# A change to a kernel

A Trainium2 kernel in raw Bass. Each change is traced through the code before it is run; then its result is given, and at the end why.

## The inputs

From the reference program:

~~~python
D_MODEL = 1024
BATCH = 1
SEQ = 1024
DEPTH = 1
CHUNK = 64
Q_BLOCK = 128
A_HEADS = 8
A_HEAD_DIM = 64
B_Q_HEADS = 16
B_KV_HEADS = 2
B_GROUP = B_Q_HEADS // B_KV_HEADS
B_HEAD_DIM = 64
WINDOW = 128
WINDOW_CHUNKS = WINDOW // CHUNK
NUM_BUCKETS = 32
MAX_DISTANCE = 128
TOTAL_HEADS = A_HEADS + B_Q_HEADS
D_FF = 4 * D_MODEL
DEEPNORM_ALPHA = (2 * DEPTH) ** 0.25
DEEPNORM_BETA = (8 * DEPTH) ** -0.25
LN_EPS = 1e-5
NEG_INF = -1e30
A_QK_WIDTH = A_HEADS * 2 * A_HEAD_DIM
A_V_WIDTH = A_HEADS * 2 * A_HEAD_DIM
B_Q_WIDTH = B_Q_HEADS * B_HEAD_DIM
B_KV_WIDTH = B_KV_HEADS * B_HEAD_DIM
IN_WIDTH = 2 * A_QK_WIDTH + A_V_WIDTH + B_Q_WIDTH + 2 * B_KV_WIDTH + 2 * D_MODEL
kernel_name = 'hybrid_diffattn_swa_sink_gated_deepnorm'
_drawn_inputs = setup_inputs
def setup_inputs(seed: int = 0) -> dict:
    key = jax.random.key(seed)
    ks = jax.random.split(key, 24)
    nrm = jax.random.normal
    f_in = D_MODEL ** -0.5
    col_scale = jnp.concatenate([
        jnp.ones((2 * A_QK_WIDTH,)), jnp.full((A_V_WIDTH,), DEEPNORM_BETA),
        jnp.ones((B_Q_WIDTH + B_KV_WIDTH,)), jnp.full((B_KV_WIDTH,), DEEPNORM_BETA),
        jnp.ones((2 * D_MODEL,))]) * f_in
    return {
        'x': nrm(ks[0], (BATCH, SEQ, D_MODEL)),
        'ln_in_g': 1.0 + 0.02 * nrm(ks[1], (D_MODEL,)),
        'ln_in_b': 0.02 * nrm(ks[2], (D_MODEL,)),
        'rel_bias': 0.5 * nrm(ks[3], (NUM_BUCKETS, TOTAL_HEADS)),
        'w_in': nrm(ks[4], (DEPTH, D_MODEL, IN_WIDTH)) * col_scale,
        'lambda_q1': 0.1 * nrm(ks[5], (DEPTH, A_HEAD_DIM)),
        'lambda_k1': 0.1 * nrm(ks[6], (DEPTH, A_HEAD_DIM)),
        'lambda_q2': 0.1 * nrm(ks[7], (DEPTH, A_HEAD_DIM)),
        'lambda_k2': 0.1 * nrm(ks[8], (DEPTH, A_HEAD_DIM)),
        'subln_g': 1.0 + 0.02 * nrm(ks[9], (DEPTH, 2 * A_HEAD_DIM)),
        'sinks': 0.5 * nrm(ks[10], (DEPTH, B_Q_HEADS)),
        'w_branch_a': nrm(ks[11], (DEPTH, A_V_WIDTH, D_MODEL)) * (DEEPNORM_BETA * A_V_WIDTH ** -0.5),
        'w_branch_b': nrm(ks[12], (DEPTH, B_Q_WIDTH, D_MODEL)) * (DEEPNORM_BETA * B_Q_WIDTH ** -0.5),
        'w_out': nrm(ks[13], (DEPTH, D_MODEL, D_MODEL)) * (DEEPNORM_BETA * f_in),
        'ln1_g': 1.0 + 0.02 * nrm(ks[14], (DEPTH, D_MODEL)),
        'ln1_b': 0.02 * nrm(ks[15], (DEPTH, D_MODEL)),
        'w_ff1': nrm(ks[16], (DEPTH, D_MODEL, D_FF)) * (DEEPNORM_BETA * f_in),
        'w_ff2': nrm(ks[17], (DEPTH, D_FF, D_MODEL)) * (DEEPNORM_BETA * D_FF ** -0.5),
        'ln2_g': 1.0 + 0.02 * nrm(ks[18], (DEPTH, D_MODEL)),
        'ln2_b': 0.02 * nrm(ks[19], (DEPTH, D_MODEL)),
    }
def setup_inputs(seed=0):
    import zlib
    import numpy as np
    out = dict(_drawn_inputs(seed))
    spreads = {}
    factors = {'lambda_q1': 200.0,
     'lambda_k1': 5.041,
     'lambda_q2': 7.362,
     'lambda_k2': 8.0,
     'subln_g': 26.971,
     'sinks': 200.0,
     'w_branch_b': 14.882,
     'ln1_g': 7.881,
     'ln1_b': 7.885,
     'ln2_g': 24.738,
     'ln2_b': 24.024}
    for name, (base, spread) in spreads.items():
        noise = np.random.default_rng([zlib.crc32(name.encode()), seed]).standard_normal(out[name].shape)
        drawn = base * np.exp(spread * noise) if base else spread * noise
        out[name] = __import__('jax').numpy.asarray(drawn.astype(out[name].dtype))
    for name, factor in factors.items():
        out[name] = (out[name] * factor).astype(out[name].dtype)
    return out
~~~

## The kernel

This version passes the check below. Parts that the changes do not touch are left out, as marked.

~~~python
import math
from contextlib import ExitStack
import numpy as np
import concourse.bass as bass
from concourse import mybir
F32 = mybir.dt.float32
F32R = mybir.dt.float32r
ALU = mybir.AluOpType
ACT = mybir.ActivationFunctionType
P = 128
SEQ = 1024
DM = 1024
KT = DM // P
NT = SEQ // P
HALF = 512
CHUNK = 64
HD = 64
A_HEADS = 8
# ... lines 19 to 23 left out
ALPHA = 2.0 ** 0.25
# ... lines 25 to 27 left out
SCALE = HD ** -0.5
LINE = 384
NEAR = 255
Q_A, K_A, V_A, Q_B, K_B, V_B, G_A, G_B = 0, 1024, 2048, 3072, 4096, 4224, 4352, 5376
TILES = ([(k, h) for h in range(A_HEADS) for k in ("qa", "ka", "va")]
# ... lines 33 to 35 left out
TILE = {t: n for n, t in enumerate(TILES)}
FF0 = TILE[("ff", 0)]
# ... lines 38 to 42 left out
FIRST = 3
ORDER = [(_n, _half) for _half in range(2) for _n in range(FIRST)]
for _n, (_kind, _i) in enumerate(TILES):
    if _n < FIRST:
# ... lines 47 to 52 left out
LAST = [max(POS[(_n, 0)], POS[(_n, 1)]) for _n in range(len(TILES))]
B_GROUP = POS[(TILE[("qb", 0)], 1)]
def freed(kind_by_act, group):
    return sum((TILES[ORDER[g][0]][0] in FREED_BY_ACT) == kind_by_act for g in range(group + 1))
def count_of(kinds, group):
    return sum(TILES[ORDER[g][0]][0] in kinds for g in range(group + 1))
MLP_FREED = freed(False, 2 * FF0 - 1)
# ... lines 60 to 89 left out
def program(nc, x, ln_in_g, ln_in_b, rel_bias, w_in, lambda_q1, lambda_k1, lambda_q2, lambda_k2, subln_g, sinks,
# ... lines 91 to 96 left out
    with ExitStack() as ctx:
        def sb(name, shape, dt=F32):
            return ctx.enter_context(nc.sbuf_tensor(name, shape, dt))
        def sem(name):
            return ctx.enter_context(nc.semaphore(name))
# ... lines 102 to 104 left out
        hT = [sb("hT_hi", [P, KT, SEQ], F32R), sb("hT_lo", [P, KT, SEQ], F32R)]
# ... lines 106 to 108 left out
        w_raw = sb("w_raw", [P, KT, P])
        w = [sb("w_hi", [P, 2, KT, P], F32R), sb("w_lo", [P, 2, KT, P], F32R)]
        o_buf = sb("o_buf", [P, DM])
        bias_b_buf = sb("bias_b_buf", [P, DM])
        bias_b = [t[:, 0:768].rearrange("p (j m k) -> p j m k", j=2, m=2) for t in (bias_b_buf, o_buf)]
        ident = sb("ident", [P, P])
        small = sb("small", [P, 260])
        unused = sb("unused", [P, P])
        k_b = [t[:, 2, :] for t in y]
        ROWS = (slice(0, HD), slice(HD, P))
        q_odd = [nc.alloc_sbuf_tensor_at(f"q_odd{i}", [P, 2, SEQ], F32R, offset=y_at + (4 * KT + 2 + 2 * i) * SEQ * 4) for i in range(2)]
        q_a = [[[t[:, m, :] for t in pair] for m in range(2)] for pair in (y, q_odd)]
        k_a = [[t[:, 2 + slot, :] for t in y] for slot in range(2)]
        w_third = [y[1][:, 4 + part, :].rearrange("p (t c) -> p t c", t=KT) for part in range(2)]
        v_a = y[0][:, 4:6, :].rearrange("p s (t r e) -> p (s t) r e", r=2, e=P)
        v_main = [t[:, 4:6, :].rearrange("p s k -> p (s k)")[:, 0:NT * 192].rearrange("p (t c) -> p t c", t=NT) for t in y]
        v_side = [t[:, 7, :].rearrange("p (t c) -> p t c", t=NT) for t in y]
        pT = [[t.rearrange("p (t q) -> p t q", q=P) for t in (s[:, r, :] for r in range(2))] for s in (y[1][:, 4:6, :], p_more)]
        pT_b = [[t[:, slot, 0:768] for t in y] for slot in (3, 6)]
        q_b = [t[:, 0:2, :].rearrange("p h (j q) -> p h j q", j=2) for t in y]
        s_b = mix[:, 0:2, :].rearrange("p s k -> p (s k)")[:, 0:1568].rearrange("p (s c k) -> p s c k", s=2, c=4)
        p_b = mix[:, 2:4, 0:768]
        o_sum = o_buf[:, 0:512].rearrange("p (s e) -> p s e", s=2)
        o_rows = o_buf[:, 512:1024].rearrange("p (s e) -> p s e", s=4)
        s_a = mix[:, 0:4, :].rearrange("p (s m) k -> p s m k", m=2)
        vT = aux[0][:, 0, :]
# ... lines 135 to 137 left out
        line_sb = mix[0:A_HEADS + B_HEADS, 2, 0:LINE]
        gb_rows = mix[0:2 * KT, 2, HALF:HALF + P]
        gb_cols = small[:, 224:224 + 2 * KT]
        h_full = mix[:, 0:2, :].rearrange("p s (j q) -> p (s j) q", j=2)
        onehot = mix[0:BUCKETS, 3, 0:LINE]
        table = mix[0:BUCKETS, 3, 512:512 + A_HEADS + B_HEADS]
        lam_rows = mix[:, 3, 600:600 + 4 * HD].rearrange("p (n d) -> p n d", n=4)
        ln_late = [o_buf[:, :], bias_b_buf[:, :]]
        y_full = [nc.alloc_sbuf_tensor_at(f"y_full{i}", [P, KT, SEQ], F32, offset=y_at + i * KT * SEQ * 4) for i in range(2)]
        (u, w2), (u_full, w2_full) = (
# ... lines 148 to 153 stand in the diff
                   [mix[:, 2 + t // 2, t % 2 * HALF:(t % 2 + 1) * HALF] for t in range(QUARTER)],
                   [res[:, 4 + t, HALF:DM] for t in range(QUARTER)],
                   [res[:, 4 + t, 0:HALF] for t in range(QUARTER)],
                   [mix[:, t // 2, t % 2 * HALF:(t % 2 + 1) * HALF] for t in range(QUARTER)],
                   [res[:, t, 0:HALF] for t in range(QUARTER)],
                   [res[:, t, HALF:DM] for t in range(QUARTER)]]
        eps = small[:, 0:1]
        neg_lam = small[:, 1:2]
        sub_g = small[:, 2:3]
        lam_e = small[:, 4:8]
# ... lines 164 to 178 left out
        GEMM, SC, TR, PV = banks[0:2], banks[2:5], banks[5:7], banks[7]
        TURN = TR + SC[1:3]
        RING = [banks[2], banks[3], banks[4], banks[7]]
        RING8 = RING + [banks[5], banks[6], banks[0], banks[1]]
        ln_in_loaded = sem("ln_in_loaded")
        table_loaded = sem("table_loaded")
        gb_loaded = sem("gb_loaded")
        gb_turned = sem("gb_turned")
        h_turned = sem("h_turned")
        h_hi = sem("h_hi")
# ... lines 189 to 194 stand in the diff
        ln_in_scaled = sem("ln_in_scaled")
        y_freed = sem("y_freed")
        const_loaded = sem("const_loaded")
        x_loaded = [sem(f"x_loaded{t}") for t in range(NT)]
        raw_loaded = sem("raw_loaded")
        w_hi_done = sem("w_hi_done")
        w_lo_done = sem("w_lo_done")
        gemm_done = sem("gemm_done")
        freed_act = sem("freed_act")
# ... lines 204 to 261 left out
        u_hi = sem("u_hi")
        u_lo = sem("u_lo")
        lam_act = sem("lam_act")
        lam_dve = sem("lam_dve")
        eps_ready = sem("eps_ready")
        dve_chain = sem("dve_chain")
        stored = sem("stored")
        y_norm = sem("y_norm")
        sq_done = sem("sq_done")
        mean_ready = sem("mean_ready")
# ... lines 272 to 277 stand in the diff
            by_pool = n in WO_POOL
            return wo_lo[0 if by_pool else 1], sum((m in WO_POOL) == by_pool for m in WO_ORDER[:WO_ORDER.index(n) + 1])
        def w_source(kind, n):
            cols = {"qa": Q_A, "ka": K_A, "va": V_A, "kb": K_B, "vb": V_B, "ga": G_A, "gb": G_B}
            if kind == "qb":
                src = w_in[0].rearrange("(t p) c -> p t c", p=P)
                return [(w_raw[:, :, g * HD:(g + 1) * HD],
                         src[:, :, Q_B + (n + 8 * g) * HD:Q_B + (n + 8 * g + 1) * HD]) for g in range(2)]
            if kind == "mb":
                return [(w_raw[g * HD:(g + 1) * HD, :, :],
                         w_branch_b[0, g * HALF:(g + 1) * HALF, n * P:(n + 1) * P].rearrange("(t p) c -> p t c", p=HD))
                        for g in range(2)]
            if kind in cols:
                src = w_in[0, :, cols[kind] + n * P:cols[kind] + (n + 1) * P]
            elif kind == "ma":
                src = w_branch_a[0, :, n * P:(n + 1) * P]
# ... lines 294 to 300 stand in the diff
        def probs_tiles(batch):
            kind = batch[0]
            if kind == "pa":
                _, h, i, b = batch
                return [(n, s_a[:, i % 2, 0, (4 * b + n) * P:(4 * b + n + 1) * P]) for n in range(min(4, i + 1 - 4 * b))]
            if kind == "pb":
                _, s, b = batch
                if b == 0:
                    return [(2 * m + j, p_b[:, s % 2, (2 * j + m) * P:(2 * j + m + 1) * P]) for m in range(2) for j in range(2)]
                return [(j, p_b[:, s % 2, HALF + j * P:HALF + (j + 1) * P]) for j in range(2)]
# ... lines 311 to 313 left out
            src = vT
            return [(n, src[:, (4 * batch[2] + n) * P:(4 * batch[2] + n + 1) * P]) for n in range(4)]
        def batch_views(batch, part):
# ... lines 317 to 326 left out
            if kind == "va":
                b = batch[2]
                return [(v_a[:, 4 * b:4 * b + 4, part, :], bank[:, :, :])]
            if kind == "vb":
                tiles = slice(4 * batch[2], 4 * batch[2] + 4)
                return ([(v_main[part].rearrange("p t (g e) -> p t g e", e=HD)[:, tiles, 0:3:2, :], bank.rearrange("p t (g e) -> p t g e", g=2))]
                        + [(v_side[part][g * HD:(g + 1) * HD, tiles, g * HD:(g + 1) * HD], bank[CHUNK:P, :, g * HD:(g + 1) * HD]) for g in range(2)])
            _, t, b = batch
            dst = hT if kind == "h1" else y
            return [(dst[part][:, 4 * b:4 * b + 4, t * P:(t + 1) * P], bank[:, :, :])]
# ... lines 337 to 346 stand in the diff
            def by_tile(a):
                a = a if len(a.shape) == 1 else a[0]
                return a.rearrange("(t p) -> t p", p=P)
            for t in range(NT):
                sp.dma_start(res[:, t, :], x[0, t * P:(t + 1) * P, :]).then_inc(x_loaded[t], 16)
                if t == 1:
                    constants(gb_loaded, (ident[:, :], identity), (gb_rows[0:KT], by_tile(ln_in_g)), (gb_rows[KT:2 * KT], by_tile(ln_in_b)))
                if t == 3:
                    load_weights(0)
                if t == 5:
                    constants(table_loaded, (onehot, bucket_onehot), (table, rel_bias))
# ... lines 358 to 363 stand in the diff
            def repeat_lines(g):
                sp.dma_start(bias_rows[8 * g:8 * g + 8],
                             bass.AP(bias_line.tensor, 8 * g * LINE, [[LINE, 8], [0, P], [1, LINE]])).then_inc(rows_dram[g], 16)
            def skewed(head, first, n):
                return bass.AP(bias_rows.tensor, head * P * LINE + NEAR + first, [[LINE - 1, P], [1, n]])
            def load_bias_a(h):
                if h >= 2:
                    sp.wait_ge(scores_read, SCORE[("a", h - 1, 0, 0, 0)])
                sp.dma_start(bias_a[:, h % 2, SEQ - 2 * P:SEQ], skewed(h, -P, 2 * P)).then_inc(bias_loaded[h % 2], 16)
            def load_residual(t):
                sp.wait_ge(merged_lo, 2 * (t + 1))
                sp.dma_start(res[:, t, :], x_spill[t * P:(t + 1) * P, :]).then_inc(res_loaded[t], 16)
            def load_bias_b(g):
                if g == 1:
                    sp.wait_ge(sq_done, A_HEADS * NT)
                    for slot in range(4):
                        sp.wait_ge(o_stored[slot], 16 * A_HEADS * NT // 4)
                if g >= 2:
                    sp.wait_ge(scores_read, SCORE[("b", g - 1, 0, 0, 0)])
                for j in range(2):
                    for m in range(2):
# ... lines 385 to 391 stand in the diff
                    load_bias_a(0)
                    for t in range(NT):
                        sp.wait_ge(ln_done, t + 1)
                        sp.dma_start(x_spill[t * P:(t + 1) * P, :], res[:, t, :]).then_inc(spilled, 16)
                if n in (3, 4):
                    repeat_lines(n - 2)
                if kind == "qa" and i >= 1:
                    load_bias_a(i)
                if kind == "va" and i == 1:
                    sp.wait_ge(rows_dram[1], 16)
# ... lines 402 to 405 left out
                if n >= 3 and TILES[n - 3][0] == "mb":
                    c = TILES[n - 3][1]
# ... lines 408 to 416 left out
                if n >= 3 and TILES[n - 3][0] == "ma" and TILES[n - 3][1] < 4:
                    c = TILES[n - 3][1]
# ... lines 419 to 425 left out
                if kind == "ma" and i == KT - 1:
                    load_weights(n + 1)
# ... lines 428 to 444 left out
            def load_w2(s, row):
# ... lines 446 to 449 left out
                at = s * 2 + row
                src = ff2[:, bass.ds(at if isinstance(s, int) else sp.snap(at), 1), :]
                sp.dma_start(w2_full[:, 5 * row:5 * row + 2, :], src.rearrange("p n (h c) -> p (n h) c", h=2)).then_inc(w2_loaded[row], 16)
            def load_ff1(s, n):
                sp.wait_ge(w_lo_done, s * 2 + (FF0 + n))
                col = s * (2 * P) + n * P
                col = col if isinstance(s, int) else sp.snap(col)
                for g in range(2):
                    sp.dma_start(w_raw[:, g * 4:g * 4 + 4, :], ff1[:, g * 4:g * 4 + 4, bass.ds(col, P)]).then_inc(raw_loaded, 16)
# ... lines 459 to 496 left out
        def _(pe):
# ... lines 498 to 501 left out
            def group(n, half, kts=range(KT)):
                g = POS[(n, half)]
                if kts[0] == 0:
                    pe.wait_ge(w_lo_done, n + 1)
                    if g >= 2:
                        act = TILES[ORDER[g - 2][0]][0] in FREED_BY_ACT
                        pe.wait_ge(freed_act if act else freed_dve, freed(act, g - 2))
                right = y if TILES[n][0] in ("ma", "mb") else hT
                for t in kts:
                    mm = three(GEMM[g % 2][:, :], [w_tile(n, part)[:, t, :] for part in range(2)],
                               [a[:, t, half * HALF:(half + 1) * HALF] for a in right], t == 0, t == KT - 1)
                    if n == FF0 - 1 and half == 1 and t < KT - 1:
# ... lines 514 to 516 left out
            def transposes(batch):
# ... lines 518 to 520 left out
                for at, src in probs_tiles(batch):
                    mm = pe.transpose(TR[n % 2][:, at * P:(at + 1) * P], src, ident[:, :])
                mm.then_inc(tr_done, 1)
            def scores(units, pieces):
                if units[1] >= 3:
                    pe.wait_ge(scores_read, units[1] - 2)
                for queries, keys, at in pieces:
                    for left, right in ((0, 0), (0, 1), (1, 0)):
                        for m in range(2):
                            rows = slice(m * HD, (m + 1) * HD)
                            mm = pe.matmul(SC[units[m] % 3][:, at:at + keys.stop - keys.start], queries[left][rows],
                                           k_b[right][rows, keys], start=not (left or right), stop=left == 1)
                            if left == 1 and at == pieces[-1][2]:
# ... lines 534 to 536 left out
            def turn_tokens(n):
                half, kt = n // KT, n % KT
                if n >= 4:
                    pe.wait_ge(h_full_done, n - 3)
                for t in range(4):
                    if kt == 0:
                        pe.wait_ge(ln_done, 4 * half + t + 1)
                    mm = pe.transpose(TURN[n % 4][:, t * P:(t + 1) * P], res[:, 4 * half + t, kt * P:(kt + 1) * P], ident[:, :])
# ... lines 545 to 554 left out
            for kt in (0, 4):
                group(1, 0, range(kt, kt + 4))
                for n in range(2):
                    turn_tokens(KT + kt // 2 + n)
            for kt in range(0, KT, 2):
                group(2, 0, range(kt, kt + 2))
                turn_tokens(KT + 4 + kt // 2)
            for kt in range(KT):
                pe.wait_ge(*turned_lo(KT + kt))
                group(0, 1, [kt])
# ... lines 565 to 576 left out
            for h in range(A_HEADS):
                at = 0
                for i in range(NT):
# ... lines 580 to 582 left out
                    def block_a(c, i=i):
                        keys = slice(c * HALF, min((c + 1) * HALF, (i + 1) * P))
# ... lines 585 to 595 left out
                    for piece in range(HALVES[i]):
                        group(*ORDER[6 * (h + 1) + at // 2], range(at % 2 * 4, at % 2 * 4 + 4))
                        at += 1
# ... lines 599 to 615 left out
            def scores_b(s):
                g, i = s // NT, s % NT
                half, at = i // 4, i % 4 * P
                if i % 4 == 0:
                    pe.wait_ge(freed_dve, freed(False, POS[(TILE[("qb", 2 * g + 1)], half)]))
                scores([SCORE[("b", g, i, m, 0)] for m in range(2)],
                       [([t[:, half, j, at:at + P] for t in q_b], slice(i * P - CHUNK if i else 0, (i + 1) * P), j * 192 + (0 if i else CHUNK))
# ... lines 623 to 684 left out
            for at, n in enumerate(WO_ORDER):
                pe.wait_ge(merged_lo, 2 * n + 2)
                pe.wait_ge(*wo_split(n))
                for g in range(4):
                    t, half = g // 2, g % 2
                    mm = three(RING[g][:, :], [a[:, n, t * P:(t + 1) * P] for a in hT],
                               [a[:, n, half * HALF:(half + 1) * HALF] for a in y], at == 0, at == KT - 1)
                    if at == KT - 1:
# ... lines 693 to 698 left out
            for t in range(2, NT):
                for half in range(2):
                    pe.wait_ge(ring_read, ring - 3)
                    for n in range(KT):
                        mm = three(RING[ring % 4][:, :], [a[:, n, t * P:(t + 1) * P] for a in hT],
# ... lines 704 to 709 left out
            def hidden(s, k, kts=range(KT)):
                n, half = FF_ORDER[k]
                if kts[0] == 0:
                    pe.wait_ge(w_lo_done, s * 2 + (FF0 + n + 1))
# ... lines 714 to 716 left out
                for t in kts:
                    mm = three(GEMM[k % 2][:, :], [a[:, n, t, :] for a in w],
                               [a[:, t, half * HALF:(half + 1) * HALF] for a in hT], t == 0, t == KT - 1)
# ... lines 720 to 753 left out
                    hidden(s, piece)
                result(s)
            for s in (FAST, FAST + 1):
                for piece in range(4):
                    hidden(s, piece)
            last_result()
        @block.scalar
        def _(act):
            splits = [0]
# ... lines 763 to 772 stand in the diff
                for dst, src in batch_views(batch, 0):
                    ins = act.activation(dst, src, ACT.Copy, scale=scale)
                ins.then_inc(tr_hi, 1)
            def group_hi(n, half):
                kind, h = TILES[n]
                g = POS[(n, half)]
                act.wait_ge(gemm_done, g + 1)
                cols = slice(half * HALF, (half + 1) * HALF)
                src = GEMM[g % 2][:, :]
                if kind == "qa":
                    for m in range(2):
                        ins = act.activation(q_a[h % 2][m][0][ROWS[m], cols], src[ROWS[m]], ACT.Copy, scale=SCALE)
                    ins.then_inc(qk_hi, 1)
                elif kind == "ka":
                    for m in range(2):
                        ins = act.activation(k_a[h % 2][m][ROWS[m], cols], src[ROWS[m]], ACT.Copy)
                    ins.then_inc(qk_hi, 1)
                elif kind == "qb":
                    act.activation(q_b[0][:, half, h % 2, :], src, ACT.Copy, scale=SCALE).then_inc(qk_hi, 1)
                elif kind == "kb":
                    act.activation(k_b[0][:, cols], src, ACT.Copy).then_inc(qk_hi, 1)
                elif kind in ("va", "vb"):
                    act.activation(vT[:, cols], src, ACT.Copy).then_inc(freed_act, 1)
                else:
                    act.activation(res[:, h, cols], src, ACT.Sigmoid).then_inc(freed_act, 1)
            def double_queries(h):
                act.wait_ge(qk_hi, count_of(("qa", "ka", "kb", "qb"), POS[(TILE[("qa", h)], 1)]))
                for m in range(2):
                    hi = q_a[h % 2][m][0]
                    ins = act.activation(hi[ROWS[1 - m]], hi[ROWS[m]].bitcast(F32), ACT.Copy)
                ins.then_inc(q_doubled, 1)
# ... lines 804 to 810 left out
            def tokens_hi(n):
                act.wait_ge(h_full_done, n + 1)
                act.activation(hT[0][:, n % KT, n // KT * HALF:(n // KT + 1) * HALF], h_full[:, n % 4, :], ACT.Copy).then_inc(h_hi, 1)
# ... lines 814 to 825 left out
            split_weights(0)
            normed(3)
            deviation(4)
            for n in range(KT):
                tokens_hi(n)
                if n in (1, 4):
                    deviation(5 + n // 4)
                    normed(4 + n // 4)
                if n == 3:
                    act.wait_ge(line_done, 1)
                    act.activation(line_sb, SC[0][0:A_HEADS + B_HEADS, 0:LINE], ACT.Copy).then_inc(line_sb_done, 1)
            split_weights(1)
            deviation(NT - 1)
# ... lines 839 to 848 stand in the diff
            act.wait_ge(lam_dve, 1)
            act.activation(lam_e[:, 2:4], lam_e[:, 0:2], ACT.Exp).then_inc(lam_act, 1)
            group_hi(0, 1)
            double_queries(0)
            group_hi(1, 1)
            split_weights(FIRST)
            group_hi(2, 1)
            def store_rows(n):
                h, i = n // NT, n % NT
                act.wait_ge(o_scaled, n + 1)
                act.dma_start(o_spill[i * P:(i + 1) * P, h * P:(h + 1) * P], o_rows[:, n % 4, :]).then_inc(o_stored[n % 4], 16)
            def out_rows(n, h, i):
# ... lines 861 to 864 left out
                act.activation(o_rows[:, n % 4, :], o_sum[:, n % 2, 0:P], ACT.Copy, scale=inv[:, i % 4, 0:1]).then_inc(o_scaled, 1)
# ... lines 866 to 878 left out
            for h in range(A_HEADS):
                at = 0
                for i in range(NT):
# ... lines 882 to 884 left out
                    for piece in range(HALVES[i]):
                        done = ORDER[6 * (h + 1) + at // 2] if at % 2 else None
                        if done and i != 1:
                            group_hi(*done)
                        at += 1
# ... lines 890 to 904 left out
                    if i in splits_at:
                        split_weights(3 * (h + 1) + splits_at.index(i) + 1)
            def yb_high(c, rows_read):
                act.wait_ge(scores_done, SCORE[("b", rows_read // NT, rows_read % NT, 1, 0)] + 1)
                act.wait_ge(ob_read, (c // 2 + 1) * NT)
                act.activation(y[0][:, c, :], res[:, c, :], ACT.Copy).then_inc(yb_hi, 1)
            def gate_raw(n, half):
                act.wait_ge(gemm_done, POS[(n, half)] + 1)
                act.activation(res[:, TILES[n][1], half * HALF:(half + 1) * HALF], GEMM[POS[(n, half)] % 2][:, :], ACT.Copy).then_inc(freed_act, 1)
            def o_rows_b(s):
                g, i = s // NT, s % NT
                act.wait_ge(pv_done, A_HEADS * NT + s + 1)
                act.activation(res[:, 2 * g:2 * g + 2, i * P:(i + 1) * P], PV[:, 0:2 * P].rearrange("p (j q) -> p j q", j=2), ACT.Copy).then_inc(ob_read, 1)
# ... lines 918 to 920 left out
            for s in range(B_STEPS):
# ... lines 922 to 947 left out
                if s % NT in (1, 3):
                    split_weights(TILE[("qb", 0)] + s // NT * 2 + s % NT // 2 + 2)
# ... lines 950 to 952 left out
            split_weights(TILE[("gb", 2)])
# ... lines 954 to 959 left out
            def out_hi(n):
# ... lines 961 to 965 left out
                act.activation(y[0][:, n, :], mix[:, n % 4, :], ACT.Copy).then_inc(wo_hi, 1)
            for kind in ("b", "a"):
                for c in range(KT):
# ... lines 969 to 971 left out
                    elif c >= 2:
                        act.wait_ge(ob_read, B_STEPS)
                        act.activation(y[0][:, c, :], res[:, c, :], ACT.Copy).then_inc(yb_hi, 1)
# ... lines 975 to 978 left out
                    split_weights(TILE[("g" + kind, c)] + 1)
# ... lines 980 to 989 left out
                for c in range(KT):
                    split_weights(TILE[("m" + kind, c)] + 1)
                    if kind == "a":
                        for half in range(2):
# ... lines 994 to 997 left out
                            cols = slice(half * HALF, (half + 1) * HALF)
                            act.activation(hT[0][:, c, cols], res[:, c, cols], ACT.Copy).then_inc(merged_hi, 1)
            for n in WO_ORDER[3:]:
                out_hi(n)
            for t in range(NT):
                deviation_late(NT + t, t, mix[:, 3, :])
                if t >= 1:
                    for b in range(2):
                        batch_hi(("h1", t - 1, b))
            for b in range(2):
# ... lines 1008 to 1014 stand in the diff
                act.activation(block, GEMM[k % 2][:, :], ACT.Relu).then_inc(u_cut, 1)
            def w2_high(slot):
                act.activation(w2[0][:, slot, :], w2_full[:, slot, :], ACT.Copy).then_inc(w2_hi, 1)
            def u_high(slot):
                act.activation(u[0][:, slot, :], u_full[:, slot, :], ACT.Copy).then_inc(u_hi, 1)
            ff1_hi(0, 1)
            with act.Fori(0, FAST) as s:
                act.wait_ge(w2_formed, s * 4 + 1)
                w2_high(0)
# ... lines 1024 to 1042 left out
            def w2_tail_high(n):
                act.wait_ge(w2_loaded[n % 2], 16 * (FAST + 1 + n // 2))
                for b in (W2_TAIL[n], W2_TAIL[n] + 1):
                    act.activation(y_block[0][:, b, :], y_block_full[1][:, b, :], ACT.Copy).then_inc(w2_hi, 1)
            def u_tail_high(piece):
# ... lines 1048 to 1050 left out
                act.activation(y_block[0][:, b, :], y_block_full[1][:, b, :], ACT.Copy).then_inc(u_hi, 1)
# ... lines 1052 to 1067 left out
        def _(pool):
            splits = [0]
            def split_weights(upto):
                while splits[0] <= min(upto, len(TILES) - 1):
                    n = splits[0]
                    pool.wait_ge(w_hi_done, n + 1)
                    for at in range(0, KT, 2):
                        ins = pool.tensor_tensor(w_tile(n, 1)[:, at:at + 2], w_raw[:, at:at + 2, :], w_tile(n, 0)[:, at:at + 2].bitcast(F32), ALU.subtract)
                    ins.then_inc(w_lo_done, 1)
                    splits[0] += 1
            def bias_a_rest(h):
                slot = h % 2
                pool.wait_ge(bias_loaded[slot], 16 * (h // 2 + 1))
                pool.tensor_copy(bias_a[:, slot, 0:SEQ - 2 * P], bias_a[:, slot, SEQ - 2 * P:SEQ - 2 * P + 1].broadcast_to([P, SEQ - 2 * P])).then_inc(bias_ready, 1)
            pool.memset(eps, EPS).then_inc(eps_ready, 1)
            def zero_rows(pair):
                for m in range(2):
                    pool.memset(pair[m][1].bitcast(F32), 0.0).then_inc(q_zero, 1)
            zero_rows(q_a[0])
            split_weights(0)
# ... lines 1088 to 1097 stand in the diff
            zero_rows(q_a[1])
            for n in range(FIRST, TILE[("qb", 1)] + 1):
                if n == TILE[("vb", 0)]:
                    pool.memset(v_side[0].bitcast(F32), 0.0).then_inc(side_zero, 1)
                split_weights(n)
                kind, i = TILES[n]
                if kind == "qa":
                    bias_a_rest(i)
            def set_sink(s):
                pool.tensor_copy(s_b[:, s % 2, :, 192:193], sink_b[:, s // NT, :].unsqueeze(2)).then_inc(sink_set, 1)
# ... lines 1108 to 1110 left out
            for s in range(B_STEPS):
# ... lines 1112 to 1128 left out
                if s % NT in (1, 3):
                    split_weights(TILE[("qb", 0)] + s // NT * 2 + s % NT // 2 + 2)
            for n in range(TILE[("gb", 2)], TILE[("ff", 0)] + 1):
                split_weights(n)
            for n in WO_POOL:
                pool.wait_ge(wo_hi, WO_ORDER.index(n) + 1)
                for at in range(0, DM, HALF):
                    ins = pool.tensor_tensor(y[1][:, n, at:at + HALF], mix[:, n % 4, at:at + HALF], y[0][:, n, at:at + HALF].bitcast(F32), ALU.subtract)
                ins.then_inc(wo_lo[0], 1)
            pool.wait_ge(ln_in_scaled, 2)
            for t in range(ROWS_DVE, NT):
                pool.wait_ge(res_loaded[t], 16)
                for at in range(0, DM, HALF):
                    ins = pool.tensor_tensor(res[:, t, at:at + HALF], res[:, t, at:at + HALF], ln_in[0][:, at:at + HALF], ALU.mult)
                ins.then_inc(h_gained[1], 1)
                pool.wait_ge(h_gained[1], t - ROWS_DVE + 1)
                for at in range(0, DM, HALF):
                    ins = pool.tensor_tensor(res[:, t, at:at + HALF], res[:, t, at:at + HALF], ln_in[1][:, at:at + HALF], ALU.add)
                ins.then_inc(h_rows[1], 1)
            def ff1_lo(s, n):
                pool.wait_ge(w_hi_done, s * 2 + (FF0 + n + 1))
                pool.tensor_tensor(w[1][:, n % 2], w_raw[:, :, :], w[0][:, n % 2].bitcast(F32), ALU.subtract).then_inc(w_lo_done, 1)
            def w2_low(s, n, slot):
                pool.wait_ge(w2_hi, s * PRODUCTS + (n + 1))
                pool.tensor_tensor(w2[1][:, slot, :], w2_full[:, slot, :], w2[0][:, slot, :].bitcast(F32), ALU.subtract).then_inc(w2_lo, 1)
            def u_low(s, n, slot):
                pool.wait_ge(u_hi, s * PRODUCTS + (n + 1))
                pool.tensor_tensor(u[1][:, slot, :], u_full[:, slot, :], u[0][:, slot, :].bitcast(F32), ALU.subtract).then_inc(u_lo, 1)
# ... lines 1157 to 1169 left out
            def tail_low(done, n, b, signal):
                pool.wait_ge(done, FAST * PRODUCTS + n + 1)
                pool.tensor_tensor(y_block[1][:, b, :], y_block_full[1][:, b, :], y_block[0][:, b, :].bitcast(F32), ALU.subtract).then_inc(signal, 1)
# ... lines 1173 to 1191 left out
        def _(dve):
            ticks = [0]
            def link(ins):
                ticks[0] += 1
                ins.then_inc(dve_chain, 1)
                dve.wait_ge(dve_chain, ticks[0])
            def batch_lo(batch, scale=None):
                dve.wait_ge(tr_hi, BATCH[batch] + 1)
                for (dst, src), (hi, _) in zip(batch_views(batch, 1), batch_views(batch, 0)):
                    if scale is None:
                        ins = dve.tensor_tensor(dst, src, hi.bitcast(F32), ALU.subtract)
                    else:
                        ins = dve.scalar_tensor_tensor(dst, src, scale, hi.bitcast(F32), ALU.mult, ALU.subtract)
                ins.then_inc(tr_lo, 1)
            def qk_lo(n, half):
                kind, h = TILES[n]
                g = POS[(n, half)]
                dve.wait_ge(qk_hi, count_of(("qa", "ka", "kb", "qb"), g))
                cols = slice(half * HALF, (half + 1) * HALF)
# ... lines 1211 to 1213 left out
                elif kind == "kb":
                    pieces = [[t[:, cols] for t in k_b] + [bank[:, :]]]
                elif kind == "qa":
                    dve.wait_ge(q_zero, 2 * (h % 2 + 1))
                    pieces = [[t[ROWS[m], cols] for t in q_a[h % 2][m]] + [bank[ROWS[m], :]] for m in range(2)]
                else:
                    pieces = [[k_a[h % 2][m][rows, cols] for rows in (ROWS[m], ROWS[1 - m])] + [bank[ROWS[m], :]] for m in range(2)]
                for hi, lo, src in pieces:
                    ins = dve.scalar_tensor_tensor(lo, src, 1.0 if kind in ("ka", "kb") else SCALE, hi.bitcast(F32), ALU.mult, ALU.subtract)
                ins.then_inc(freed_dve, 1)
            def moments(n, t):
                s = n % 4
                for half in range(2):
                    ins = dve.bn_stats(stats[:, 6 * half:6 * half + 6], res[:, t, half * HALF:(half + 1) * HALF])
                link(ins)
# ... lines 1229 to 1236 left out
            def tokens_full(n):
                kt = n % KT
# ... lines 1239 to 1241 left out
                dve.tensor_scalar(h_full[:, n % 4, :], TURN[n % 4][:, :], gb_cols[:, kt:kt + 1], gb_cols[:, KT + kt:KT + kt + 1],
                                  ALU.mult, ALU.add).then_inc(h_full_done, 1)
            def centre_row(n, t, gain, dst):
# ... lines 1245 to 1248 left out
                dve.scalar_tensor_tensor(dst, res[:, t, :], neg_mean[:, s:s + 1], gain, ALU.add, ALU.mult).then_inc(ln_gain, 1)
            def finish_row(n, t, src, shift):
# ... lines 1251 to 1254 left out
                dve.scalar_tensor_tensor(res[:, t, :], src, rstd[:, s:s + 1], shift, ALU.mult, ALU.add).then_inc(ln_done, 1)
            def row_and_sum(t, half, bank):
                cols = slice(half * HALF, (half + 1) * HALF)
                dve.tensor_tensor_reduce(out=res[:, t, cols], in0=res[:, t, cols], in1=bank, scale=1.0, scalar=0.0,
                                         op0=ALU.add, op1=ALU.add, accum_out=stats[:, half:half + 1]).then_inc(ring_read, 1)
            def moments_in(t):
                dve.wait_ge(x_loaded[t], 16)
                moments(t, t)
            for t in range(4):
                moments_in(t)
                if t:
                    scales(t - 1)
            scales(3)
            dve.wait_ge(gb_turned, 1)
            link(dve.tensor_copy(gb_cols, PV[:, 0:2 * KT]))
# ... lines 1270 to 1276 stand in the diff
                    moments_in(5 + n // 4)
                    scales(4 + n // 4)
            moments_in(NT - 1)
            scales(NT - 2)
            dve.wait_ge(h_hi, KT)
            dve.tensor_tensor(hT[1][:, KT - 1, 0:HALF], h_full[:, (KT - 1) % 4, :], hT[0][:, KT - 1, 0:HALF].bitcast(F32),
                              ALU.subtract).then_inc(h_lo_dve, 1)
            weights_lo(1)
            scales(NT - 1)
# ... lines 1286 to 1293 left out
            for m in range(2):
                ins = dve.tensor_tensor(lam_rows[:, 2 * m, :], lam_rows[:, 2 * m, :], lam_rows[:, 2 * m + 1, :], ALU.mult)
            link(ins)
            for m in range(2):
                ins = dve.reduce_sum(lam_e[:, m:m + 1], lam_rows[:, 2 * m, :], mybir.AxisListType.X)
            ins.then_inc(lam_dve, 1)
# ... lines 1300 to 1303 left out
            link(dve.tensor_tensor(neg_lam, lam_e[:, 3:4], lam_e[:, 2:3], ALU.subtract))
# ... lines 1305 to 1327 left out
            for h in range(A_HEADS):
                at = 0
                dve.wait_ge(bias_ready, h + 1)
                link(dve.memset(bias_a[0:CHUNK, h % 2, SEQ - CHUNK:SEQ], MASKED))
                for i in range(NT):
# ... lines 1333 to 1358 left out
                    for piece in range(HALVES[i]):
                        if at % 2 and TILES[ORDER[6 * (h + 1) + at // 2][0]][0] not in FREED_BY_ACT:
                            if piece or i == 1:
                                late = ORDER[6 * (h + 1) + at // 2]
                            else:
                                qk_lo(*ORDER[6 * (h + 1) + at // 2])
                        at += 1
# ... lines 1366 to 1382 left out
            def yb_low(c):
                dve.wait_ge(yb_hi, c + 1)
                dve.tensor_tensor(y[1][:, c, :], res[:, c, :], y[0][:, c, :].bitcast(F32), ALU.subtract).then_inc(yb_lo, 1)
            for s in range(B_STEPS):
# ... lines 1387 to 1394 left out
                for m in range(2):
                    n = SCORE[("b", g, i, m, 0)]
                    dve.wait_ge(scores_done, n + 1)
                    for j in range(2):
                        c = 2 * j + m
                        ins = dve.tensor_tensor_reduce(out=s_b[:, slot, c, first:192], in0=SC[n % 3][:, j * 192 + first:(j + 1) * 192],
                                                       in1=bias_b[g % 2][:, j, m, first:], scale=1.0, scalar=MASKED,
                                                       op0=ALU.add, op1=ALU.max, accum_out=mx4[:, slot, c:c + 1])
                    ins.then_inc(scores_read, 1)
# ... lines 1404 to 1425 left out
            def gated(kind, c, half, dst):
                g = POS[(TILE[(kind, c)], half)]
                cols = slice(half * HALF, (half + 1) * HALF)
                dve.wait_ge(gemm_done, g + 1)
                dve.tensor_tensor(dst[:, c % 4 if dst is mix else c, cols], GEMM[g % 2][:, :], res[:, c, cols], ALU.mult).then_inc(freed_dve, 1)
            def merged_low(n):
                c, cols = n // 2, slice(n % 2 * HALF, (n % 2 + 1) * HALF)
                dve.wait_ge(merged_hi, n + 1)
                dve.tensor_tensor(hT[1][:, c, cols], res[:, c, cols], hT[0][:, c, cols].bitcast(F32), ALU.subtract).then_inc(merged_lo, 1)
            def over_norms(c):
                dve.wait_ge(o_loaded[c], 16)
                for h in range(A_HEADS):
                    z = res[:, c, h * P:(h + 1) * P]
                    ins = dve.tensor_scalar(z, z, sq_sum[:, c, h:h + 1], None, ALU.mult)
                ins.then_inc(y_rows, 1)
# ... lines 1441 to 1468 left out
            def out_low(n):
                dve.wait_ge(wo_hi, WO_ORDER.index(n) + 1)
                dve.tensor_tensor(y[1][:, n, :], mix[:, n % 4, :], y[0][:, n, :].bitcast(F32), ALU.subtract).then_inc(wo_lo[1], 1)
            for c in range(KT):
# ... lines 1473 to 1477 left out
                for half in range(2):
                    cols = slice(half * HALF, (half + 1) * HALF)
# ... lines 1480 to 1488 left out
                    dve.tensor_tensor(res[:, c, cols], res[:, c, cols], mix[:, c % 4, cols], ALU.add).then_inc(mixed, 1)
# ... lines 1490 to 1516 left out
            def form(blocks, dst, a, op, b, signal):
                dve.tensor_tensor(blocks[:, dst, :], blocks[:, a, :], blocks[:, b, :], op).then_inc(signal, 1)
            def dve_step(s):
                dve.wait_ge(w2_loaded[0], s * 16 + 16)
                form(w2_full, 2, 1, ALU.subtract, 0, w2_formed)
# ... lines 1522 to 1524 left out
                form(w2_full, 4, 6, ALU.subtract, 2, w2_formed)
                dve.wait_ge(w2_formed, s * 4 + 2)
                form(w2_full, 3, 5, ALU.subtract, 4, w2_formed)
                form(w2_full, 1, 6, ALU.subtract, 1, w2_formed)
                if isinstance(s, int):
                    for t in range(0, QUARTER, 2):
                        dve.tensor_tensor(res[:, t:t + 2, HALF:DM], res[:, t:t + 2, HALF:DM], res[:, 4 + t:6 + t, HALF:DM], ALU.subtract)
                hidden_block(s, 1, u_full[:, U_SLOT[1], :])
                dve.wait_ge(freed_dve, s * 4 + (MLP_FREED + 2))
                form(u_full, 1, 0, ALU.subtract, 2, u_formed)
# ... lines 1535 to 1537 left out
                form(u_full, 4, 3, ALU.subtract, 1, u_formed)
# ... lines 1539 to 1542 left out
                form(u_full, 6, 5, ALU.subtract, 4, u_formed)
                for j in range(PER_STEP):
# ... lines 1545 to 1547 left out
                    if not isinstance(s, int):
                        ins = dve.tensor_tensor(total, total, bank, ALU.add)
                    elif i in (0, 1, 4):
                        ins = dve.tensor_copy(total, bank)
                    else:
                        ins = dve.scalar_tensor_tensor(total, total, ALPHA, bank, ALU.mult, ALU.add)
                    ins.then_inc(ring_read, 1)
# ... lines 1555 to 1561 left out
            p6, p7 = ([mix[:, at + n, :].rearrange("p (t c) -> p t c", t=2) for n in range(2)] for at in (0, 2))
            left, right, low_left, low_right = ([res[:, at + 2 * n:at + 2 * n + 2, cols] for n in range(2)]
                                                for at in (0, 4) for cols in (slice(0, HALF), slice(HALF, DM)))
# ... lines 1565 to 1629 left out
~~~

## The check

Each version is built for the chip and then run in the instruction-level simulator with its race detector on. The run must end, and the outputs must be finite and agree with the reference within bounds. A version can fail by a data race, a semaphore race, a deadlock, NaN or inf, wrong values, a read of memory that it has not written, or a refusal by the build. The simulator fills memory that was never written with NaN and refuses most reads of bytes that still belong to an earlier tile.

## Change 1, to the kernel above

~~~diff
--- before.py
+++ after.py
@@ -148,6 +148,7 @@
             [[t[:, :, :].rearrange("p s k -> p (s k)")[:, at:at + PRODUCTS * HALF].rearrange("p (s q) -> p s q", s=PRODUCTS) for t in pair]
              for at in (0, PRODUCTS * HALF)] for pair in (y, y_full))
         u_full, w2_full = u_full[1], w2_full[1]
+        third_raw = y_full[1][:, 5, :].rearrange("p (t c) -> p t c", t=KT)
         y_block, y_block_full = ([t[:, :, :].rearrange("p s (h q) -> p (s h) q", h=2) for t in pair] for pair in (y, y_full))
         first_sum = [t[:, 7, :].rearrange("p (t c) -> p t c", t=2) for t in y_full]
         sums_of = [[first_sum[t // 2][:, t % 2, :] for t in range(QUARTER)],
@@ -189,6 +190,7 @@
         h_full_done = sem("h_full_done")
         h_lo = sem("h_lo")
         h_lo_dve = sem("h_lo_dve")
+        third_loaded = sem("third_loaded")
         rstd_ready = sem("rstd_ready")
         h_rows = [sem("h_rows_dve"), sem("h_rows_pool")]
         h_gained = [sem("h_gained_dve"), sem("h_gained_pool")]
@@ -272,6 +274,8 @@
         block = ctx.enter_context(nc.Block())
         def w_tile(n, part):
             return w_third[part] if n == FIRST - 1 else w[part][:, n % 2]
+        def raw(n):
+            return third_raw if n == FIRST - 1 else w_raw[:, :, :]
         def turned_lo(n):
             return (h_lo_dve, 1) if n == KT - 1 else (h_lo, n + (n < KT - 1))
         def wo_split(n):
@@ -294,7 +298,8 @@
             else:
                 src = w_ff1[0, :, n * P:(n + 1) * P]
             src = src.rearrange("(t p) c -> p t c", p=P)
-            return [(w_raw[:, g * 4:g * 4 + 4, :], src[:, g * 4:g * 4 + 4, :]) for g in range(2)]
+            dst = third_raw if (kind, n) == TILES[FIRST - 1] else w_raw
+            return [(dst[:, g * 4:g * 4 + 4, :], src[:, g * 4:g * 4 + 4, :]) for g in range(2)]
         def row(a):
             a = a if len(a.shape) == 1 else a[0]
             return a.partition_broadcast(P)
@@ -337,10 +342,10 @@
         @block.sync
         def _(sp):
             def load_weights(n):
-                if n >= 1:
+                if n >= 1 and n != FIRST - 1:
                     sp.wait_ge(w_lo_done, n)
                 for dst, src in w_source(*TILES[n]):
-                    sp.dma_start(dst, src).then_inc(raw_loaded, 16)
+                    sp.dma_start(dst, src).then_inc(third_loaded if n == FIRST - 1 else raw_loaded, 16)
             def constants(signal, *pairs):
                 for dst, src in pairs:
                     sp.dma_start(dst, src).then_inc(signal, 16)
@@ -358,6 +363,7 @@
             constants(const_loaded, (sink, row(sinks)), (sub_g, subln_g.rearrange("o e -> e o")),
                       *[(lam_rows[:, n, :], row(a)) for n, a in enumerate((lambda_q1, lambda_k1, lambda_q2, lambda_k2))])
             load_weights(1)
+            load_weights(2)
             sp.wait_ge(line_sb_done, 1)
             sp.dma_start(bias_line, line_sb).then_inc(line_dram, 16)
             sp.wait_ge(line_dram, 16)
@@ -385,7 +391,8 @@
                         sp.dma_start(bias_b[g % 2][:, j, m, :], skewed(A_HEADS + 2 * g + j + 8 * m, -CHUNK, 192)).then_inc(bias_b_loaded[g % 2], 16)
             for n in range(2, FF0):
                 kind, i = TILES[n]
-                load_weights(n)
+                if n > 2:
+                    load_weights(n)
                 if n == 2:
                     repeat_lines(0)
                     sp.wait_ge(rows_dram[0], 16)
@@ -763,10 +770,13 @@
             def split_weights(upto):
                 while splits[0] <= min(upto, len(TILES) - 1):
                     n = splits[0]
-                    act.wait_ge(raw_loaded, 32 * (n + 1))
+                    if n == FIRST - 1:
+                        act.wait_ge(third_loaded, 32)
+                    else:
+                        act.wait_ge(raw_loaded, 32 * (n + (n < FIRST)))
                     if n >= FIRST:
                         act.wait_ge(gemm_done, LAST[n - 2 if n != FIRST + 1 else 0] + 1)
-                    act.activation(w_tile(n, 0), w_raw[:, :, :], ACT.Copy).then_inc(w_hi_done, 1)
+                    act.activation(w_tile(n, 0), raw(n), ACT.Copy).then_inc(w_hi_done, 1)
                     splits[0] += 1
             def batch_hi(batch, scale=1.0):
                 act.wait_ge(tr_done, BATCH[batch] + 1)
@@ -839,10 +849,9 @@
             normed(NT - 2)
             normed(NT - 1)
             group_hi(0, 0)
+            split_weights(2)
             for n in range(KT, 2 * KT):
                 tokens_hi(n)
-                if n == KT + 1:
-                    split_weights(2)
                 if n == KT + 3:
                     group_hi(1, 0)
             group_hi(2, 0)
@@ -1008,7 +1017,7 @@
                 batch_hi(("h1", NT - 1, b))
             def ff1_hi(s, n):
                 act.wait_ge(gemm_done, s * 4 + (2 * FF0 + 2 * n - 2))
-                act.wait_ge(raw_loaded, s * 64 + 32 * (FF0 + n + 1))
+                act.wait_ge(raw_loaded, s * 64 + 32 * (FF0 + n))
                 act.activation(w[0][:, n % 2], w_raw[:, :, :], ACT.Copy).then_inc(w_hi_done, 1)
             def hidden_cut(s, k, block):
                 act.wait_ge(gemm_done, s * 4 + (2 * FF0 + k + 1))
@@ -1088,10 +1097,7 @@
             for n in [*range(KT - 1), *range(KT, 2 * KT)]:
                 kt, cols = n % KT, slice(n // KT * HALF, (n // KT + 1) * HALF)
                 pool.wait_ge(h_hi, n + 1)
-                for at in range(0, HALF, HALF // 2):
-                    half_cols = slice(cols.start + at, cols.start + at + HALF // 2)
-                    ins = pool.tensor_tensor(hT[1][:, kt, half_cols], h_full[:, n % 4, at:at + HALF // 2], hT[0][:, kt, half_cols].bitcast(F32), ALU.subtract)
-                ins.then_inc(h_lo, 1)
+                pool.tensor_tensor(hT[1][:, kt, cols], h_full[:, n % 4, :], hT[0][:, kt, cols].bitcast(F32), ALU.subtract).then_inc(h_lo, 1)
             splits[0] = FIRST
             bias_a_rest(0)
             pool.wait_ge(spilled, 16 * NT)
@@ -1270,7 +1276,7 @@
             moments_in(4)
             def weights_lo(n):
                 dve.wait_ge(w_hi_done, n + 1)
-                dve.tensor_tensor(w_tile(n, 1), w_raw[:, :, :], w_tile(n, 0).bitcast(F32), ALU.subtract).then_inc(w_lo_done, 1)
+                dve.tensor_tensor(w_tile(n, 1), raw(n), w_tile(n, 0).bitcast(F32), ALU.subtract).then_inc(w_lo_done, 1)
             for n in range(KT):
                 tokens_full(n)
                 if n in (1, 4):
~~~

### Trace

1. The diff, hunk by hunk.
   - Adds `third_raw`, an F32 view `[P, 8, 128]` of `y_full[1][:, 5, :]`.
   - Adds semaphore `third_loaded`.
   - Adds `raw(n)`: `third_raw` for n = 2, else `w_raw`.
   - `w_source`: the destination becomes `third_raw` for `TILES[2]`.
   - `load_weights`: tile 2 loses its `w_lo_done` wait and signals `third_loaded`.
   - SP issues `load_weights(2)` after `load_weights(1)`, and the later loop skips it.
   - ACT `split_weights`: new counts on `raw_loaded`, source `raw(n)`.
   - ACT: `split_weights(2)` moves ahead of `tokens_hi(8)`.
   - `ff1_hi`: `raw_loaded` threshold lowered by 32.
   - Pool: two 256-column subtracts for `hT[1]` become one of 512.
   - DVE `weights_lo`: source `raw(n)`.

2. Shapes. `y_full[1]` is `[P, KT, SEQ]`, so row 5 has 1024 floats, and `"p (t c) -> p t c"` with t = 8 gives `[P, 8, 128]`. `TILES` starts `("qa",0), ("ka",0), ("va",0)`, so `TILES[FIRST - 1]` is `("va", 0)`. `w_source(*TILES[2])` has kind "va", n 0, falls into `if kind in cols`, and reaches the changed return. Each half is `dst[:, g*4:g*4+4, :]`, `[P, 4, 128]` on both sides. Other tiles fail the comparison and keep `w_raw`. The `qb` and `mb` branches return earlier and write `w_raw`. The load is F32 to F32, so no cast on the SP queue.

3. Which bytes is `third_raw`? `y_full` starts at `y_at + i*KT*SEQ*4`, so `third_raw` sits 13 rows of 4 KiB past `y_at`. The allocation of `y` is left out; if its two tensors lie next to each other, this is `y[1][:, 5, :]`, which is also `w_third[1]`, the low part of tile 2. Is the overlap harmful? The high part goes to `w_third[0]` = `y[1][:, 4, :]`, row 12, which is disjoint. ACT reads `third_raw` in full and increments `w_hi_done`. DVE then does `tensor_tensor(w_tile(2,1), raw(2), w_tile(2,0).bitcast(F32), subtract)` after `wait_ge(w_hi_done, 3)`. Output and in0 have the same start, step and order, so each element is read before its own replacement. The Trainium skill warns about overlapping output only for the two-port modes with partial overlap; `tensor_tensor` has no two-port mode and this overlap is exact. The result is raw minus hi in row 13. PE reads it only behind `pe.wait_ge(w_lo_done, n + 1)` = 3.

4. Does anything else touch row 13 before or during the DMA? The early printed writers of `y` are `zero_rows(q_a[0])`, rows 0 and 1 of `y[1]`; `group_hi(0, ...)`, rows 0 and 1 of `y[0]`; and `ka`, rows 2 and 3. `v_a` is `y[0]` rows 4 and 5. `pT` set 0 is `y[1][:, 4:6]`, but it belongs to attention, after tile 2's groups, and it already shared those bytes with `w_third`. `q_odd` starts 34 rows past `y_at`. `h_full`, `line_sb`, `gb_rows`, `onehot` and `lam_rows` are in `mix`. The bodies of `deviation`, `normed` and `scales` are left out; no printed line places them in `y`.

5. First read of `third_raw`: two DMAs give `third_loaded` 16 each, and ACT waits for 32, the full count of both. The Trainium skill says a DMA's data has landed only at its full increment; 32 is the total of all increments ever made on this semaphore, so no later DMA can fill the count.

6. `raw_loaded` counts. Tiles 0, 1, 3, 4, ... each add 32. Tile 0 waits `32*(0+1)` = 32 and tile 1 waits 64. Tile 3 waits `32*3` = 96: tiles 0, 1, 3. Tile FF0 waits 32·FF0: FF0+1 tiles less tile 2. `ff1_hi(0,1)` waits `32*(FF0+1)`: tiles 0 to FF0+1 less tile 2. In a middle trip, s adds 64, matching two `load_ff1` calls of two DMAs each. The last trip has the same form. Can one tile's increments stand in for another's? Tile 1 is issued after `w_lo_done` ≥ 1, so tile 0 has landed. Tile 3 waits `w_lo_done` ≥ 3, so tile 1 has landed and been consumed. No mixing.

7. Is `w_raw` overwritten too early? Tile 2 no longer touches it. Tile 3's load waits `sp.wait_ge(w_lo_done, 3)`, reached only with Pool's tile 0 and DVE's tiles 1 and 2. Both reads of tile 1 are over by then.

8. `w_hi_done` and `w_lo_done` order. ACT now raises `w_hi_done` to 3 earlier, ahead of `tokens_hi(8)`. The increments come from one engine, which the Trainium skill calls strict FIFO, so ≥ 2 still means tile 1's high part is done. For `w_lo_done`, tile 0 is Pool's and tile 1 is DVE's. Could tile 1 count first? Its high part needs `raw_loaded` 64, which needs tile 1's load, which needs `w_lo_done` ≥ 1. Only Pool can supply that one. DVE's tile 2 follows DVE's tile 1 if its call does; that call lies in left-out lines, and Pool jumps over it with `splits[0] = FIRST`.

9. The wait removed from SP. Before, `w_lo_done` ≥ 2 also stood ahead of `repeat_lines(0)` and `load_bias_a(0)`. Is it still needed there? `repeat_lines` reads `bias_line` behind `sp.wait_ge(line_dram, 16)`, and `load_bias_a(0)` reads rows behind `rows_dram[0]`. Its destination `bias_a` is defined in left-out lines; the printed early writers (`res`, `mix`, `hT`, `w`, `small`, `y`) show no clash. The spills keep `sp.wait_ge(ln_done, t + 1)`. Nothing printed depended on the lost wait.

10. Deadlock from the moved `split_weights(2)`? ACT now blocks before `tokens_hi(8)` on `third_loaded`. SP reaches that load after `w_lo_done` ≥ 1, which needs Pool's `split_weights(0)` and ACT's first `split_weights(0)`, both earlier. SP's `wait_ge(line_sb_done, 1)` comes after the load. ACT's previous instruction, `group_hi(0,0)`, is unchanged. Previously `w_hi_done` 3 also needed `tokens_hi(9)`; that requirement is gone, so the DVE wait for it became weaker. No cycle closes. Writing row 12 earlier meets no printed user, and PE's `group(0,0)` and `group(1,0)` read `w[part]`.

11. Pool subtract. Output `hT[1][:, kt, cols]` is `[P, 512]`, in0 `h_full[:, n % 4, :]` is `[P, 512]`, and in1 has the same columns of `hT[0]`. n = 0 uses slot 0, columns 0:512; n = 8 slot 0, columns 512:1024; n = 15 slot 3, row 7. All are SBUF, as GpSimd needs. `h_lo` still rises once per n, so `turned_lo` holds: n = 6 waits 7, n = 8 waits 8. The full-tile increment now also covers both halves itself.

12. Weighing. The riskiest new access is the early DMA into row 13, later overwritten in place. It is closed by `act.wait_ge(third_loaded, 32)` for the read and `dve.wait_ge(w_hi_done, n + 1)` for the overwrite. Residual doubt lies in left-out early helpers, a left-out `raw_loaded` wait, and where `bias_a` lives. The forecast is that the version passes.

Verdict before the run: it passes the check (chance of passing: 88 in 100).

### Result

The version passed the check. It also gave the right result on a Trainium2 chip.

## Why change 1 passed

A near version failed with a semaphore race:

~~~text
SemaphoreRace: Activation (I-8603) waits for semaphore $125 raw_loaded >= 64, which can be met by SP (I-81) (incremented it to 48), SP (I-82) (incremented it to 64) and also by SP (I-83) (incremented it to 80), SP (I-84) (incremented it to 96): on hardware the wait may pass after either.
~~~

From that version to this one:

~~~diff
--- before.py
+++ after.py
@@ -120,5 +120,4 @@
         q_a = [[[t[:, m, :] for t in pair] for m in range(2)] for pair in (y, q_odd)]
         k_a = [[t[:, 2 + slot, :] for t in y] for slot in range(2)]
-        third_raw_at = 5
         w_third = [y[1][:, 4 + part, :].rearrange("p (t c) -> p t c", t=KT) for part in range(2)]
         v_a = y[0][:, 4:6, :].rearrange("p s (t r e) -> p (s t) r e", r=2, e=P)
@@ -150,5 +149,5 @@
              for at in (0, PRODUCTS * HALF)] for pair in (y, y_full))
         u_full, w2_full = u_full[1], w2_full[1]
-        third_raw = y_full[1][:, third_raw_at, :].rearrange("p (t c) -> p t c", t=KT)
+        third_raw = y_full[1][:, 5, :].rearrange("p (t c) -> p t c", t=KT)
         y_block, y_block_full = ([t[:, :, :].rearrange("p s (h q) -> p (s h) q", h=2) for t in pair] for pair in (y, y_full))
         first_sum = [t[:, 7, :].rearrange("p (t c) -> p t c", t=2) for t in y_full]
@@ -192,4 +191,5 @@
         h_lo = sem("h_lo")
         h_lo_dve = sem("h_lo_dve")
+        third_loaded = sem("third_loaded")
         rstd_ready = sem("rstd_ready")
         h_rows = [sem("h_rows_dve"), sem("h_rows_pool")]
@@ -346,5 +346,5 @@
                     sp.wait_ge(w_lo_done, n)
                 for dst, src in w_source(*TILES[n]):
-                    sp.dma_start(dst, src).then_inc(raw_loaded, 16)
+                    sp.dma_start(dst, src).then_inc(third_loaded if n == FIRST - 1 else raw_loaded, 16)
             def constants(signal, *pairs):
                 for dst, src in pairs:
@@ -771,5 +771,8 @@
                 while splits[0] <= min(upto, len(TILES) - 1):
                     n = splits[0]
-                    act.wait_ge(raw_loaded, 32 * (n + 1))
+                    if n == FIRST - 1:
+                        act.wait_ge(third_loaded, 32)
+                    else:
+                        act.wait_ge(raw_loaded, 32 * (n + (n < FIRST)))
                     if n >= FIRST:
                         act.wait_ge(gemm_done, LAST[n - 2 if n != FIRST + 1 else 0] + 1)
@@ -1015,5 +1018,5 @@
             def ff1_hi(s, n):
                 act.wait_ge(gemm_done, s * 4 + (2 * FF0 + 2 * n - 2))
-                act.wait_ge(raw_loaded, s * 64 + 32 * (FF0 + n + 1))
+                act.wait_ge(raw_loaded, s * 64 + 32 * (FF0 + n))
                 act.activation(w[0][:, n % 2], w_raw[:, :, :], ACT.Copy).then_inc(w_hi_done, 1)
             def hidden_cut(s, k, block):
~~~

Starting tile 2's load early was most likely to break the load counting. SP now issues `load_weights(1)` and `load_weights(2)` with no wait between them, because `if n >= 1 and n != FIRST - 1` skips the wait for tile 2. Four DMAs can then be in flight at once.

In the near version all four incremented `raw_loaded`. ACT's wait for tile 1, `32 * (n + 1)` = 64, could be met by I-81 and I-82 (to 48 and 64) or by I-83 and I-84 (80 and 96), the latter pair matching tile 2. The message states that rule. The Trainium skill gives the chip's reason: DMAs that share a semaphore can fill one another's count before the first has landed.

`then_inc(third_loaded if n == FIRST - 1 else raw_loaded, 16)` gives tile 2 its own semaphore. `act.wait_ge(third_loaded, 32)` is the sum of its two increments. On `raw_loaded`, tiles 0 and 1 keep their thresholds of 32 and 64. The later thresholds drop by one tile's 32: 96 instead of 128 for tile 3, and `s * 64 + 32 * (FF0 + n)` in `ff1_hi`.

The in-place split is ordered too. If `y_full[1]` overlays `y[1]`, DVE overwrites the raw tile with its low part only after `dve.wait_ge(w_hi_done, n + 1)`.

The trace in hindsight. The forecast was right. Steps 5 and 6 decided it: separate semaphores, and thresholds of 32, 64, 96 and `32*(FF0+1)`, which recount correctly.

Step 4 is loose in one place: among the early writers it puts "`ka`, rows 2 and 3". Tile `("ka", 0)` has slot 0, so it writes only row 2 of each `y` tensor; row 3 is head 1's. Row 13 stays clear either way.

Steps 3, 4, 8 and 9 leaned on left-out lines: where `y` and `bias_a` lie, the early helpers, and where `weights_lo(2)` is called. The pass shows no fault there in the simulator, and the chip gave the right result; it does not reveal the layout.

To carry over. When a load is moved up so that it can be in flight beside an earlier one, check that each has its own semaphore unless every wait on a shared one counts both, and recount every later threshold on the semaphore that lost increments, loop bodies included.
